# A change to a kernel

A Trainium2 kernel in raw Bass. Each change is traced through the code before it is run; then its result is given, and at the end why.

## The inputs

From the reference program:

~~~python
D_MODEL = 2048
BATCH = 1
SEQ = 256
DEPTH = 1
HEAD_DIM = 128
DIL_GROUPS = ((128, 1), (512, 4), (2048, 16))
HEADS_PER_DIL_GROUP = 4
N_HEADS_A = HEADS_PER_DIL_GROUP * len(DIL_GROUPS)
N_HEADS_B = 4
WIDTH_A = N_HEADS_A * HEAD_DIM
WIDTH_B = N_HEADS_B * HEAD_DIM
A_OUT = HEADS_PER_DIL_GROUP * HEAD_DIM
D_IN = 3 * WIDTH_A + 3 * WIDTH_B + 2 * D_MODEL
D_FF = 5632
CONV_WIDTH = 3
PLE_DIM = 256
BLOCK = 128
RMS_EPS = 1e-6
ALIBI_MAX = 8.0
N_Q_HEADS = 16
N_KV_HEADS = 2
HEAD_DIM_2 = 64
Q_PER_KV = N_Q_HEADS // N_KV_HEADS
WINDOW = 128
ATTN_WIDTH = N_Q_HEADS * HEAD_DIM_2
KV_WIDTH = N_KV_HEADS * HEAD_DIM_2
SSM_GROUP = 16
SSM_GROUPS = 32
SSM_WIDTH = SSM_GROUP * SSM_GROUPS
SSM_STATE = 64
DT_MIN = 0.001
DT_MAX = 0.1
IN_COLS = ATTN_WIDTH + 2 * KV_WIDTH + SSM_WIDTH + 2 * D_MODEL
NEG_BIG = -1e30
_drawn_inputs = setup_inputs
def setup_inputs(seed=0):
    out = dict(first_inputs(seed))
    for name, value in second_inputs(seed + 1).items():
        if name != "x":
            out[name + "_2"] = value
    return out
def setup_inputs(seed=0):
    import zlib
    import numpy as np
    out = dict(_drawn_inputs(seed))
    spreads = {}
    factors = {'conv_b': 6.741,
     'attn_norm_g_2': 8.0,
     'b_in_2': 8.0,
     'attn_sinks_2': 8.0,
     'ssm_a_re_2': 64.0,
     'ssm_a_im_2': 64.0,
     'ssm_log_dt_2': 64.0,
     'ssm_b_re_2': 64.0,
     'ssm_b_im_2': 64.0,
     'ssm_c_re_2': 64.0,
     'ssm_c_im_2': 64.0,
     'b_glu_2': 8.0,
     'ffn_norm_g_2': 5.733,
     'conv_b_2': 8.0,
     'final_norm_g_2': 7.775}
    for name, (base, spread) in spreads.items():
        noise = np.random.default_rng([zlib.crc32(name.encode()), seed]).standard_normal(out[name].shape)
        drawn = base * np.exp(spread * noise) if base else spread * noise
        out[name] = __import__('jax').numpy.asarray(drawn.astype(out[name].dtype))
    for name, factor in factors.items():
        out[name] = (out[name] * factor).astype(out[name].dtype)
    return out
~~~

## The kernel

This version passes the check below. Parts that the changes do not touch are left out, as marked.

~~~python
import math
from contextlib import ExitStack
import numpy as np
import concourse.bass as bass
from concourse import mybir
F32 = mybir.dt.float32
F32R = mybir.dt.float32r
I32 = mybir.dt.int32
ALU = mybir.AluOpType
ACT = mybir.ActivationFunctionType
AX = mybir.AxisListType
P = 128
TOK = 256
D = 2048
DT = D // P
FF = 5632
FT = FF // P
# ... lines 18 to 25 left out
QA, KA, VA, QB, KB, VB, GATE_A, GATE_B = 0, 12, 24, 36, 40, 44, 48, 64
# ... lines 27 to 61 left out
class Stage:
    def __init__(self, name, slots, bodies, x, x_ready, evac):
        self.name, self.slots, self.bodies = name, slots, bodies
        self.x, self.x_ready, self.evac = x, x_ready, evac
        self.crossed, self.spare, self.late, self.hi_first = (), None, {}, None
        self.written_out, self.left_first = 1, 0
        self.banks, self.lag = None, 1
        self.pieces = [-(-kt // PIECE_KT) for _, _, kt, _ in slots]
        self.ppb = sum(self.pieces)
        assert self.ppb % RING == 0
    def walk(self, first):
        crossed = self.crossed if first else ()
        return list(crossed) + [(s, j) for s, n in enumerate(self.pieces) for j in range(n) if (s, j) not in crossed]
    def through(self, i, s):
        if isinstance(i, int) and i == 0:
            return max(n for n, (at, _) in enumerate(self.walk(True)) if at == s) + 1
        return i * self.ppb + sum(self.pieces[:s + 1])
def place(stages):
    piece = group = 0
    done = {"act": 0, "dve": 0}
    owner, before, last = [], [], {}
    for st in stages:
        st.piece0, st.group0, st.evac0 = piece, group, done[st.evac]
# ... lines 85 to 94 left out
    for st in stages:
        st.owner, st.before = owner, before
    return piece, group
def build(nc, a, out):
    with ExitStack() as ctx:
        def sb(name, shape, dt=F32, scope=ctx):
            return scope.enter_context(nc.sbuf_tensor(name, shape, dt))
        def sem(name):
            return ctx.enter_context(nc.semaphore(name))
        hT = sb("hT", [P, DT, TOK])
        with ExitStack() as scope:
            m2T = sb("m2T", [P, DT, TOK], scope=scope)
        act_hi = sb("act_hi", [P, DT, TOK], F32R)
# ... lines 108 to 121 left out
        pT = sb("pT", [P, 2, TOK])
        rstd = sb("rstd", [P, TOK])
        small_c = sb("small_c", [P, 2])
        half_b = sb("half_b", [P, PROJ2 - GATE_AT])
        sinks = sb("sinks", [P, HEADS_2])
        ssm, ssm_i = sb("ssm", [P, 30, STATE_TILES]), sb("ssm_i", [P, STATE_TILES], I32)
# ... lines 128 to 134 stand in the diff
        def param(name, j):
            return par[:, PAR[name][0] + j:PAR[name][0] + j + 1]
        def param_at(name, j):
            return par[:, bass.ds(PAR[name][0] + j, 1)]
        ident, ones, tri = table("ident"), table("ones"), table("tri")
        ONES_AT = TAB["ones"][0]
        def over(kept, *buffers):
# ... lines 142 to 147 left out
        T = TOK
# ... lines 149 to 153 left out
        mT, eT, tmp, sg, sq_x = over(
# ... lines 155 to 157 left out
        pooled = lambda n: n - (n > 2)
# ... lines 159 to 163 left out
        p_hi, p_lo = over(2 * FT * T, ("p_hi", [P, 2, T], F32R), ("p_lo", [P, 2, T], F32R))
# ... lines 165 to 171 left out
        vtok = tab[:, 2 * BLK:2 * BLK + T].rearrange("p (k c) -> p k c", k=2)
        turn_t = tab[:, 2 * BLK + T:2 * BLK + 3 * T].rearrange("p (k t) -> p k t", k=2)
        x2_hi, x2_lo, glu_v, glu_g = over(
            PROJ2 * T, ("x2_hi", [P, 16, T], F32R), ("x2_lo", [P, 16, T], F32R), ("glu_v", [P, 4, T]), ("glu_g", [P, 4, T]))
# ... lines 176 to 181 stand in the diff
        ps_o = ctx.enter_context(nc.psum_tensor("ps_o", [P, 512], F32))
        ps_n = ctx.enter_context(nc.psum_tensor("ps_n", [P, 512], F32))
        x_landed = [sem(f"x_landed{i}") for i in range(4)]
        par_landed, tab_landed, p_landed = sem("par_landed"), sem("tab_landed"), sem("p_landed")
# ... lines 186 to 189 left out
        piece_used = sem("piece_used")
        evacuated = {"act": sem("evac_act"), "dve": sem("evac_dve")}
        x_hi_ready = sem("x_hi_ready")
        split_ready = sem("split_ready")
        f_ready = sem("f_ready")
        consts, halved = sem("consts"), sem("halved")
        gained = sem("gained")
        resid_ready = sem("resid_ready")
# ... lines 198 to 203 stand in the diff
        gates_open = sem("gates_open")
        gated, gated_hi = sem("gated"), sem("gated_hi")
        biased_ready = sem("biased_ready")
# ... lines 207 to 228 left out
        def cols(w, kt, x0, step, at=0):
            return (a[w], lambda i: i * (step // G * P) + at // G * P, kt, x0)
        def main_x(first):
            return lambda j: (split_ready, first + j + 1)
        act_x, f_x, p_x = (act_hi, act_lo), (f_hi, f_lo), (p_hi, p_lo)
# ... lines 234 to 240 stand in the diff
        sum_split = at
        STORES = ((0, 1), (1, 1), (2, 2), (4, 4), (8, 4), (12, 2), (14, 1), (15, 1))
        tiles = lambda w, ts: [cols(w, 16, 0, 0, t * P) for t in ts]
        branch1 = [s for k in range(2) for s in
                   (cols("w_branch_a", 4, 0, 2 * G, k * G), cols("w_branch_b", 4, 4, 2 * G, k * G))]
        branch2 = [s for k in range(4) for s in
                   (cols("w_branch_attn_2", 8, 0, 4 * G, k * G), cols("w_branch_ssm_2", 4, 12, 4 * G, k * G))]
        pair = lambda w: [cols(w, 16, 0, 2 * G), cols(w, 16, 0, 2 * G, G)]
        quad = lambda w, kt: [cols(w, kt, 0, 4 * G, k * G) for k in range(4)]
        st_in = Stage("in", pair("w_in"), QB // 4, act_x, main_x(SPLIT["mix"]), "dve")
        st_mix = Stage("mix", tiles("w_in", range(QB, QB + 36, 2)), 1, act_x, None, "dve")
        st_rest = Stage("rest", [cols("w_in", 16, 0, 2 * G, (QB + 36) * P), cols("w_in", 16, 0, 2 * G, (QB + 38) * P)],
                        2, act_x, None, "dve")
        st_branch = Stage("branch", branch1, 4, (y_hi, y_lo), lambda j: (split_ready, SPLIT["y1"] + 2), "dve")
        st_out = Stage("out", pair("w_out"), 4, act_x, main_x(SPLIT["merged"]), "act")
        st_up = Stage("up", [cols("w_up", 16, 0, 2 * G, at) for at in (0, FF, G, FF + G)], 11, act_x,
# ... lines 257 to 263 stand in the diff
        st_glu = Stage("glu", [cols("w_glu_2", 4, 8, 0, k * G) for k in range(4)], 1, (x2_hi, x2_lo),
                       lambda j: (split_ready, SPLIT["ssm_y"] + 1), "act")
        st_in2c = Stage("in2c", tiles("w_in_2", ORDER_2[21:]), 1, act_x, None, "dve")
        st_branch2 = Stage("branch2", branch2, 2, (x2_hi, x2_lo), lambda j: (split_ready, SPLIT["ssm"] + 1), "dve")
        st_out2 = Stage("out2", pair("w_out_2"), 4, act_x, main_x(SPLIT["merged2"]), "dve")
# ... lines 269 to 275 stand in the diff
        st_in.crossed, st_in.spare, st_in.written_out, st_in.hi_first = ACROSS, ps_a, 2, 0
        st_in.late = {13: [(0, 0)], 14: [(0, 1)], 15: [(1, 0)]}
        st_up.crossed, st_up.spare, st_up.hi_first = ACROSS, ps_a, 8
# ... lines 279 to 285 stand in the diff
        place(stages)
        def bodies(eng, st, body):
            end = st.bodies - st.left_first
            for i in range(st.written_out):
# ... lines 290 to 295 left out
        def bank_of(st, i, s):
            if st.spare and isinstance(i, int) and i == 0 and s < 2:
                return st.spare[s]
            if st.banks is not None:
                kind, n = st.banks[s % len(st.banks)]
                return (bank if kind == "bank" else ps_t)[n]
            return bank[(st.group0 + s) % 2]
        def with_epilogue(eng, st, piece, epilogue, beside=None, carried=None, carry_at=None, ahead=0, late=None):
# ... lines 304 to 331 left out
        def _(sp):
            sp.dma_start(par[:, 0:DT], a["params"][:, 0:DT]).then_inc(first_landed, 16)
            for st in stages:
                def states(n):
# ... lines 336 to 351 left out
                    for m in which(at_rot, STATE_TILES, n):
                        if m >= ROT_RING:
                            sp.wait_ge(x_ready, m - ROT_RING + 1)
                            sp.wait_ge(x_im_ready, m - ROT_RING + 1)
                        sp.wait_ge(rot_kept[m % 2], 16 * (m // 2 + 1))
                        sp.dma_start(rot[:, m % ROT_RING, :, :].rearrange("p i t -> p (i t)"), rot_dram[m, :, :]
                                     ).then_inc(rot_landed[m % ROT_RING], 16)
                    for m in which(at_stack, STATE_TILES, n):
                        if m < 2:
                            continue
                        sp.wait_ge(u_split, m // 8 + 1)
                        if m >= STATE_RING:
                            sp.wait_ge(v_ready, m - STATE_RING + 1)
                        stack_u(sp, m)
                def matrices(n):
                    for c in which(lambda c: at_chunk(c) - 3, 4, n):
                        sp.wait_ge(piece_used, st_down.piece0)
                        if c:
                            sp.wait_ge(b_split, c)
                        sp.dma_start(b_raw[0:96, :, :], a["bc_pad"][0:96, 4 * c:4 * c + 4, 0:TOK]).then_inc(b_raw_landed, 16)
                    if n == 20:
                        sp.dma_start(c_raw[:, :, :], a["bc_pad"][:, :, TOK:]).then_inc(c_raw_landed, 16)
                def body(i, first, st=st):
                    at_row = [col(i) if isinstance(i, int) else sp.snap(col(i)) for _, col, _, _ in st.slots]
                    for at, (s, j) in enumerate(st.walk(first)):
# ... lines 377 to 380 left out
                        if not (first and st.piece0 + at < RING):
                            sp.wait_ge(lo_ready, q - RING + 1)
                            sp.sem_inc(slots_freed, 1)
# ... lines 384 to 390 left out
                        if st is st_in and first and 1 <= at < 4:
                            if at == 1:
                                sp.wait_ge(x_landed[0], 16)
                            sp.dma_start(hT[:, 4 * at:4 * at + 4, :], a["xT"][:, 4 * at:4 * at + 4, :]
                                         ).then_inc(x_landed[at], 16)
                        if st is st_in and first and at == 4:
                            sp.dma_start(ones, a["tables"][:, ONES_AT:]).then_inc(ones_landed, 16)
                        if st is st_in and isinstance(i, int) and i == 1 and at == 2:
# ... lines 399 to 404 stand in the diff
            for n, (t, k) in enumerate(STORES):
                if n % 2 == 0:
                    sp.wait_ge(split_ready, at + n + 1)
                    sp.dma_start(out[:, t:t + k, :], hT[:, t:t + k, :]).then_inc(stored, 16)
            sp.wait_ge(stored, 16 * len(STORES))
        @block.tensor
        def _(pe):
            def mm(o, l, r, start, stop):
                return pe.matmul(o, l, r, start=start, stop=stop, skip_group_check=True)
            def stream(st, beside=None, inside=None):
                xh, xl = st.x
                def body(i, first):
                    for at, (s, j) in enumerate(st.walk(first)):
                        _, _, kt, x0 = st.slots[s]
                        ps = bank_of(st, i, s)
                        if j == 0 and isinstance(i, int):
                            before = st.before[st.group0 + i * len(st.slots) + s]
                            if before is not None:
                                eng, n = st.owner[before]
                                pe.wait_ge(evacuated[eng], n)
                        elif j == 0:
                            behind = 2 if st.banks is None else len(st.banks)
                            pe.wait_ge(evacuated[st.evac], st.evac0 + i * len(st.slots) + s + 1 - behind)
# ... lines 428 to 430 left out
                        if first and s == 0 and st.hi_first is not None:
# ... lines 432 to 435 left out
                            for t in range(n):
                                if t % 2 == 0:
                                    pe.wait_ge(x_hi_ready, st.hi_first + 2 * j + t // 2 + 1)
# ... lines 439 to 465 left out
                        if apart and j == st.pieces[s] - 1:
                            pe.wait_ge(lo_ready, q + 1)
                            for c in range(2):
# ... lines 469 to 476 left out
                                last.then_inc(piece_used if c else left_ready, 1)
# ... lines 478 to 493 left out
                        last.then_inc(piece_used, 1)
# ... lines 495 to 499 left out
            def sum_squares(n):
                if n == 0:
                    pe.wait_ge(ones_landed, 16)
                if n == 2:
                    pe.wait_ge(quarters_added, 1)
                    mm(ps_n[:, 0:TOK], ones, eT[:, 0, :], True, False)
                    mm(ps_n[:, 0:TOK], ones, eT[:, 1, :], False, True).then_inc(sum_ready, 1)
                    return
                if n in COLUMNS:
                    for k in range(3):
# ... lines 510 to 516 stand in the diff
                        for t in range(2):
                            last = mm(ps_n[:, t:t + 1], sq[:, t * P:(t + 1) * P], ones[:, 0:1], k == 0 and t == 0, k == 2)
                    last.then_inc(sum_ready, 1)
                    return
                pe.wait_ge(sq_used, 8 * pooled(n) + 7)
                mm(ps_n[:, 0:TOK], ones, sq_sum(n)[:, 0, :], True, False)
                pe.wait_ge(sq_ready, 8 * pooled(n) + 8)
                mm(ps_n[:, 0:TOK], ones, sq_slot(n, 1)[:, 0, :], False, False)
                mm(ps_n[:, 0:TOK], ones, sq_slot(n, 1)[:, 1, :], False, True).then_inc(sum_ready, 1)
            def spread_columns(n):
                pe.wait_ge(factors_ready, COLUMNS.index(n) + 1)
                for t in range(2):
                    last = mm(ps_n[:, TOK + t * P:TOK + (t + 1) * P], col[:, t:t + 1].to_broadcast([P, P]), ident, t == 0, t == 1)
                last.then_inc(spread, 1)
            def idle(n):
                for _ in range(n):
                    mm(ps_o[:, 0:TOK], ones, table("distw")[:, 0:TOK], True, True)
# ... lines 534 to 543 left out
            def mixer_1(n):
                if n == 4:
                    pe.wait_ge(evacuated["dve"], st_mix.evac0)
# ... lines 547 to 657 left out
            for _ in range(12):
                mm(ps_n[:, 0:TOK], rstd[:, 0:P], rstd[:, :], True, True)
            stream(st_in, sums_beside(0))
            pe.wait_ge(tab_landed, 16)
            stream(st_mix, None, mixer_1)
# ... lines 663 to 675 stand in the diff
            stream(st_glu)
            stream(st_in2c)
            stream(st_branch2)
            stream(st_out2)
# ... lines 680 to 685 left out
        def _(act):
            def hi(st):
                def piece(i, j, s):
# ... lines 689 to 691 left out
                    act.wait_ge(raw_landed[k], 16 * (st.piece0 // RING + j // RING + 1) + i * (16 * st.ppb // RING))
                    if not (isinstance(i, int) and q < RING):
                        act.wait_ge(piece_used, q - RING + 1)
                    act.activation(w_hi[:, k, 0:n, :], w_raw[:, k, 0:n, :], ACT.Copy).then_inc(hi_ready, 1)
                return piece
            def ahead(st, pieces):
                for at in pieces:
                    hi(st)(0, at, st.walk(True)[at][0])
            def stream(st, epilogue=None, beside=None, carried=None, carry_at=None, ahead=0, late=None):
                return with_epilogue(act, st, hi(st), epilogue, beside, carried, carry_at, ahead, late)
            def whole(st, i, s):
                act.wait_ge(piece_used, st.piece0 + st.through(i, s))
            def square(n, j, k, src):
# ... lines 705 to 714 stand in the diff
                    act.activation(dst[:, bass.ds(2 * pair, 2), :], ps, ACT.Copy).then_inc(evacuated["act"], 1)
                return ep
            def square_residual(st, n, done, done0):
                def ep(i, s):
                    pair = i * len(st.slots) + s
                    act.wait_ge(done, done0 + pair + 1)
                    square(n, pair, s % 2, hT[:, bass.ds(2 * pair, 2), :])
                return ep
            def root(n):
                act.wait_ge(sum_ready, n + 1)
                if n in COLUMNS:
                    act.activation(col, ps_n[:, 0:2], ACT.Sqrt, bias=eps[:, 0:1], scale=1.0 / D).then_inc(std_ready, 1)
                    return
                act.activation(rstd[:, :], ps_n[:, 0:TOK], ACT.Sqrt, bias=eps[:, 0:1],
                               scale=1.0 / D).then_inc(std_ready, 1)
# ... lines 730 to 736 stand in the diff
                if n == 0 and c == 0:
                    act.wait_ge(first_landed, 16)
# ... lines 739 to 745 stand in the diff
                for t in range(4 * c, 4 * c + 4):
                    if n == 2 and t == 4 * c + 2:
                        act.wait_ge(resid_ready, 2 * c + 2)
# ... lines 749 to 754 stand in the diff
                        round_up(n, piece)
                    if n == 0 and 4 <= piece < 11:
                        for j in ((0, 1) if piece == 4 else (piece - 3,)):
                            square(n, j, j % 2, hT[:, 2 * j:2 * j + 2, :])
# ... lines 759 to 761 left out
            def open_gates(st):
                def ep(i, s):
# ... lines 764 to 766 left out
                    act.wait_ge(evacuated["dve"], st_mix.evac0 + n + 1)
# ... lines 768 to 770 left out
            def round_gated(st):
                def ep(i, s):
                    if s % 2 == 1 or isinstance(i, int) and i == 0 and s == 0:
                        return
                    pair = i * 2 + s // 2 - 1
                    act.wait_ge(gated, pair + 1)
                    act.activation(act_hi[:, bass.ds(2 * pair, 2), :], proj1[:, bass.ds(GATE_A + 2 * pair, 2), :],
                                   ACT.Copy, scale=0.5).then_inc(gated_hi, 1)
                return ep
            def add_bias(st):
                def ep(i, s):
                    tile = ORDER_2[{st_in2: 0, st_in2b: 20, st_in2c: 21}[st] + s]
                    gate = tile >= GATE_AT
                    act.wait_ge(evacuated["dve"], st.evac0 + s + 1)
# ... lines 785 to 831 left out
            def mixer_2(n, last_ple):
# ... lines 833 to 841 left out
                if n in (10, 30):
                    pair = n // 30
# ... lines 844 to 861 left out
                for h in which(lambda h: at_head(h) + LEAD + 6, HEADS_2, n):
                    act.wait_ge(p_turned, 8 + h + 1)
                    act.activation(pT2_buf, ps_t[1][:, 0:BLK], ACT.Copy).then_inc(pt_kept, 1)
                for h in which(lambda h: at_head(h) + LEAD + 3, HEADS_2, n):
# ... lines 866 to 868 left out
                    act.activation(b[:, P:BLK], b[:, P:BLK], ACT.Copy, scale=small2[:, o + 11:o + 12]).then_inc(p_norm, 1)
                for h in which(lambda h: at_head(h) + LEAD + 8, HEADS_2, n):
                    if h % 2:
                        act.wait_ge(o_ready, 8 + h // 2 + 1)
                        act.activation(proj2[:, Q2 + h // 2, :], ps_n[:, 0:TOK], ACT.Copy).then_inc(o_kept, 1)
            def gelu_gate(st, base, func):
                def ep(i, s):
# ... lines 876 to 878 left out
                    act.wait_ge(evacuated["dve"], st.evac0 + 2 * i + 1)
# ... lines 880 to 883 left out
            act.dma_start(hT[:, 0:4, :], a["xT"][:, 0:4, :]).then_inc(x_landed[0], 16)
# ... lines 885 to 889 left out
            last = stream(st_rest, open_gates(st_rest), None, last)
            stream(st_branch, round_gated(st_branch), None, last)
            def last_gated(piece):
                if piece == 1:
# ... lines 894 to 900 stand in the diff
            act.wait_ge(sq_used, 8 * pooled(1) + 6)
            act.activation(sq_slot(1, 1)[:, 0, :], ps[:, 0:TOK], ACT.Square).then_inc(left_squared, 1)
            whole(st_out, end, 1)
# ... lines 904 to 916 stand in the diff
                        act.activation(eT[:, x, :], hT[:, x, :], ACT.Square).then_inc(quarter_squared, 1)
                if piece == 13:
                    root(2)
            last = stream(st_up, gelu_gate(st_up, 0, ACT.Gelu_apprx_tanh), beside_up, ahead=4)
            def scan_tables(n):
                for c in which(at_chunk, 4, n):
# ... lines 923 to 925 left out
                    act.activation(b_new[0:96, :, :], b_raw[0:96, :, :], ACT.Copy).then_inc(b_rounded, 1)
# ... lines 927 to 932 left out
                for m in which(at_store, STATE_TILES, n):
                    act.wait_ge(rot_ready, m + 1)
                    act.activation(rot_new[:, m % 2, NEG_SIN, :], rot_new[:, m % 2, SIN, :], ACT.Copy,
                                   scale=-1.0).then_inc(negated, 1)
                    act.wait_ge(negated, m + 1)
                    act.dma_start(rot_dram[m, :, :], rot_new[:, m % 2, :, :].rearrange("p i t -> p (i t)")
# ... lines 939 to 955 stand in the diff
                if not (isinstance(i, int) and n == 0):
                    act.wait_ge(ple_used, n)
                act.activation(sg[:, :, :], bank_of(st_gate, i, s)[:, :].rearrange("p (c t) -> p c t", c=2),
                               ACT.Sigmoid).then_inc(evacuated["act"], 1)
# ... lines 960 to 972 left out
            def glu(i, s):
                whole(st_glu, i, s)
                dst, func = (glu_v, ACT.Identity) if s < 2 else (glu_g, ACT.Sigmoid)
# ... lines 976 to 979 left out
                last.then_inc(evacuated["act"], 1)
# ... lines 981 to 986 left out
            def square_and_weigh(i, s):
                square_6(i, s)
                act.drain()
                pair = i * len(st_down2.slots) + s
# ... lines 991 to 996 left out
            act.wait_ge(sq_used, 8 * pooled(6) + 6)
            act.wait_ge(left_added, 1)
            act.activation(sq_slot(6, 1)[:, 0, :], hT[:, 14, :], ACT.Square).then_inc(left_squared, 1)
            act.wait_ge(evacuated["dve"], st_down2.evac0 + 8)
            act.activation(sq_slot(6, 1)[:, 1, :], hT[:, 15, :], ACT.Square).then_inc(sq_ready, 1)
# ... lines 1002 to 1006 left out
            for n, (t, k) in enumerate(STORES):
                if n % 2:
                    act.wait_ge(split_ready, sum_split + n + 1)
                    act.dma_start(out[:, t:t + k, :], hT[:, t:t + k, :]).then_inc(stored, 16)
        @block.vector
        def _(dve):
# ... lines 1013 to 1021 left out
            def ahead(st, pieces):
                for at in pieces:
                    lo(st)(0, at, st.walk(True)[at][0])
            def stream(st, epilogue=None, beside=None, carried=None, carry_at=None, ahead=0):
                return with_epilogue(dve, st, lo(st), epilogue, beside, carried, carry_at, ahead)
            def whole(st, i, s):
                dve.wait_ge(piece_used, st.piece0 + st.through(i, s))
            def split(src, hi, lo):
# ... lines 1030 to 1039 stand in the diff
                dve.drain()
            over_tokens = rstd[:, :].unsqueeze(1).to_broadcast([P, 2, TOK])
            def round_off(n, c):
                rounded = {0: 0, 2: 8, 3: 16, 4: 24, 5: 32}[n] + 2 * c
                gain = {0: "g_mix_pre", 2: "g_ffn_pre", 3: None, 4: "attn_norm_g_2", 5: "ffn_norm_g_2"}[n]
                if gain is None:
                    x = slice(4 * c, 4 * c + 4)
                    dve.wait_ge(x_hi_ready, rounded + 2)
                    dve.tensor_tensor(act_lo[:, x, :], hT[:, x, :], act_hi[:, x, :].bitcast(F32),
                                      ALU.subtract).then_inc(split_ready, 1)
                    return
                for t in range(4 * c, 4 * c + 4):
                    if t % 2 == 0:
                        dve.wait_ge(x_hi_ready, rounded + t % 4 // 2 + 1)
                    last = dve.scalar_tensor_tensor(out=act_lo[:, t, :], in0=hT[:, t, :], scalar=param(gain, t),
                                                    in1=act_hi[:, t, :].bitcast(F32), op0=ALU.mult, op1=ALU.subtract)
                last.then_inc(split_ready, 1)
            def round_off_beside(n, ahead=None):
                def beside(piece):
                    if piece < 3:
                        if ahead and piece < 2:
                            ahead(piece + 2)
                        round_off(n, piece + 1)
                    if piece == 7 and n != 3:
# ... lines 1064 to 1071 stand in the diff
                    dve.tensor_tensor(t, src[:, x, :], over, ALU.mult)
                    dve.drain()
                    dve.tensor_tensor(hT[:, x, :], hT[:, x, :], t, ALU.add).then_inc(resid_ready, k // 2)
            def scaled_to(st, dst, pair0=0):
                def ep(i, s):
                    whole(st, i, s)
                    t = (pair0 + i * len(st.slots) + s) * 2
                    dve.tensor_tensor(dst[:, bass.ds(t, 2), :],
                                      bank_of(st, i, s)[:, :].rearrange("p (c t) -> p c t", c=2),
                                      over_tokens, ALU.mult).then_inc(evacuated["dve"], 1)
# ... lines 1082 to 1250 left out
            def mixer_2(n):
# ... lines 1252 to 1258 left out
                if n in (9, 30):
                    pair = n // 30
# ... lines 1261 to 1363 left out
            def gated_sum_1(i, s):
# ... lines 1365 to 1368 left out
                pair = i * 2 + s // 2
# ... lines 1370 to 1397 left out
            def scaled_pairs(st, at):
                def ep(i, s):
                    whole(st, i, s)
                    t = ORDER_2[at + s]
                    dve.tensor_tensor(proj2[:, t:t + 2, :], bank_of(st, i, s)[:, :].rearrange("p (c t) -> p c t", c=2),
                                      over_tokens, ALU.mult).then_inc(evacuated["dve"], 1)
                return ep
            def ffn(st, base, w, b, tiles, value_conv):
                def ep(i, s):
# ... lines 1407 to 1409 left out
                    pair = ps[:, :].rearrange("p (c t) -> p c t", c=2)
# ... lines 1411 to 1413 left out
                    if s == 0:
                        conv(gate_y, ps, w, b, 2 * i, tiles).then_inc(evacuated["dve"], 1)
                        return
                    if value_conv:
                        conv(val_y, ps, w, b, 2 * i + FT, tiles).then_inc(evacuated["dve"], 1)
# ... lines 1419 to 1421 left out
                    else:
                        dve.tensor_tensor(val_y[:, :, :], pair, over_tokens, ALU.mult).then_inc(evacuated["dve"], 1)
# ... lines 1424 to 1427 left out
                    split(val_y[:, :, :], f_hi[:, bass.ds(2 * i, 2), :], f_lo[:, bass.ds(2 * i, 2), :]).then_inc(f_ready, 1)
                return ep
            def add_to_residual(st):
                def ep(i, s):
                    whole(st, i, s)
                    h = hT[:, bass.ds((i * len(st.slots) + s) * 2, 2), :]
                    dve.tensor_tensor(h, h, bank_of(st, i, s)[:, :].rearrange("p (c t) -> p c t", c=2),
                                      ALU.add).then_inc(evacuated["dve"], 1)
# ... lines 1436 to 1441 stand in the diff
                dve.drain()
                dve.tensor_tensor(h, h, sg[:, :, :], ALU.add).then_inc(ple_used, 1)
            dve.memset(rstd[:, :], 0.0).then_inc(zeros, 1)
# ... lines 1445 to 1458 left out
            at_b = PAR["b_in_2"][0] + GATE_AT
            dve.tensor_scalar(half_b[:, :], par[:, at_b:at_b + PROJ2 - GATE_AT], 0.5, None, ALU.mult).then_inc(halved, 1)
            last = stream(st_mix, scaled_to(st_mix, proj1, QB // 2), mixer_1, last)
# ... lines 1462 to 1477 stand in the diff
                    round_off(2, 2)
                if piece == 5:
                    normed(mT, 0, 3)
# ... lines 1481 to 1488 left out
                if piece == 9:
                    dve.tensor_tensor(eT[:, 0:4, :], eT[:, 0:4, :], eT[:, 8:12, :], ALU.add)
                    dve.drain()
                    dve.tensor_tensor(eT[:, 0:2, :], eT[:, 0:2, :], eT[:, 2:4, :], ALU.add).then_inc(quarters_added, 1)
# ... lines 1493 to 1495 left out
            def beside_down(n):
                if n == 8:
                    dve.wait_ge(p_landed, 16)
                    dve.drain()
                    split(pT[:, :, :], p_hi[:, :, :], p_lo[:, :, :]).then_inc(split_ready, 1)
# ... lines 1501 to 1507 left out
                    output_matrices(n - 31)
                if n in (39, 42):
                    turn_tables((n - 39) // 3)
# ... lines 1511 to 1525 stand in the diff
                    fed(1)
                if piece == 1:
                    round_off(3, 1)
# ... lines 1529 to 1540 left out
            split(proj2[:, U2:U2 + 4, :], x2_hi[:, 8:12, :], x2_lo[:, 8:12, :]).then_inc(split_ready, 1)
            def beside_glu(piece):
                if piece in (1, 3):
# ... lines 1544 to 1546 left out
                    split(proj2[:, Q2 + 4 * c:Q2 + 4 * c + 4, :], x2_hi[:, 4 * c:4 * c + 4, :],
                          x2_lo[:, 4 * c:4 * c + 4, :]).then_inc(split_ready, 1)
            stream(st_glu, None, beside_glu, last)
            def gate_glu(piece):
                if piece == 2:
                    dve.wait_ge(evacuated["act"], st_glu.evac0 + 4)
                    dve.tensor_tensor(glu_v[:, :, :], glu_v[:, :, :], glu_g[:, :, :], ALU.mult)
                    dve.drain()
                    split(glu_v[:, :, :], x2_hi[:, 12:16, :], x2_lo[:, 12:16, :]).then_inc(split_ready, 1)
# ... lines 1556 to 1580 left out
        def _(pool):
            def add_squares(n, then=None):
                for j in range(7):
# ... lines 1584 to 1586 left out
                    else:
                        pool.wait_ge(sq_used, 8 * pooled(n) + j)
# ... lines 1589 to 1624 left out
            def add_gained(n, src, gain, st, beside=None):
                def scale(j):
                    pool.wait_ge(evacuated["act"], st.evac0 + j + 1)
                    for t in (2 * j, 2 * j + 1):
                        last = pool.tensor_scalar(src[:, t, :], src[:, t, :], param(gain, t), None, ALU.mult)
                    last.then_inc(gained, 1)
                    if beside:
# ... lines 1632 to 1643 stand in the diff
            for n in (5, 6):
                add_squares(n)
def tables():
    t = np.zeros((P, TAB_COLS), np.float32)
# ... lines 1648 to 1651 left out
        at, n = TAB[name]
# ... lines 1653 to 1666 left out
        at, n = PAR[name]
# ... lines 1668 to 1710 left out
~~~

## The check

Each version is built for the chip and then run in the instruction-level simulator with its race detector on. The run must end, and the outputs must be finite and agree with the reference within bounds. A version can fail by a data race, a semaphore race, a deadlock, NaN or inf, wrong values, a read of memory that it has not written, or a refusal by the build. The simulator fills memory that was never written with NaN and refuses most reads of bytes that still belong to an earlier tile.

## Change 1, to the kernel above

~~~diff
--- before.py
+++ after.py
@@ -128,7 +128,7 @@
         col = sb("col", [P, 8])[:, 0:2]
         half_bias = lambda j: half_b[:, j:j + 1]
         eps, one = small_c[:, 0:1], small_c[:, 1:2]
-        COLUMNS = (1, 6)
+        COLUMNS, APART = (1, 3, 6), (1, 6)
         def table(name):
             at, n = TAB[name]
             return tab[:, at:at + n]
@@ -176,6 +176,7 @@
         rot_dram = nc.dram_tensor("rot_kept", (STATE_TILES, P, 3 * TOK), F32, kind="Internal").ap()
         b_dram = nc.dram_tensor("b_kept", (STATE_TILES, 96, TOK), F32, kind="Internal").ap()
         c_dram = nc.dram_tensor("c_kept", (P, STATE_TILES * 64), F32, kind="Internal").ap()
+        e_dram = nc.dram_tensor("e_kept", (P, 8 * TOK), F32, kind="Internal").ap()
         bank = [ctx.enter_context(nc.psum_tensor(f"bank{i}", [P, 512], F32)) for i in range(2)]
         ps_a = [ctx.enter_context(nc.psum_tensor(f"ps_a{i}", [P, 512], F32)) for i in range(2)]
         ps_t = [ctx.enter_context(nc.psum_tensor(f"ps_t{i}", [P, 512], F32)) for i in range(2)]
@@ -198,6 +199,8 @@
         sq_ready, sq_used = sem("sq_ready"), sem("sq_used")
         sum_ready, std_ready = sem("sum_ready"), sem("std_ready")
         factors_ready, spread = sem("factors_ready"), sem("spread")
+        factors_kept, normalized = sem("factors_kept"), sem("normalized")
+        e_kept, e_landed = sem("e_kept"), sem("e_landed")
         left_ready, left_added, left_squared = sem("left_ready"), sem("left_added"), sem("left_squared")
         quarter_squared, quarters_added = sem("quarter_squared"), sem("quarters_added")
         gate_act = sem("gate_act")
@@ -234,7 +237,7 @@
         G = GROUP
         SPLIT = {}
         at = 0
-        for name, n in (("mix", 4), ("y1", 2), ("merged", 4), ("ffn", 4), ("ple_in", 1), ("ple_gate", 4),
+        for name, n in (("mix", 4), ("y1", 2), ("ple_a", 1), ("merged", 4), ("ffn", 4), ("ple_in", 1), ("ple_gate", 4),
                         ("mix2", 4), ("ssm_y", 1), ("attn2", 2), ("ssm", 1), ("merged2", 4), ("ffn2", 4)):
             SPLIT[name] = at
             at += n
@@ -257,7 +260,9 @@
                       main_x(SPLIT["ffn"]), "dve")
         st_up.banks, st_up.lag = (("bank", 0), ("bank", 1), ("turn", 0), ("turn", 1)), 2
         st_down = Stage("down", quad("w_down", FT), 2, f_x, lambda j: (f_ready, 2 * j + 2), "act")
-        st_ple = Stage("ple", quad("w_ple_in", 2), 2, p_x, main_x(SPLIT["ple_in"]), "act")
+        st_ple_a = Stage("ple_a", quad("w_ple_in", 2), 1, p_x, main_x(SPLIT["ple_a"]), "act")
+        st_ple = Stage("ple", [cols("w_ple_in", 2, 0, 0, (4 + k) * G) for k in range(4)], 1, p_x,
+                       main_x(SPLIT["ple_in"]), "act")
         st_gate = Stage("ple_gate", pair("w_ple_gate"), 4, act_x, main_x(SPLIT["ple_gate"]), "act")
         st_in2 = Stage("in2", tiles("w_in_2", ORDER_2[:20]), 1, act_x, main_x(SPLIT["mix2"]), "dve")
         st_in2b = Stage("in2b", tiles("w_in_2", ORDER_2[20:21]), 1, act_x, None, "dve")
@@ -269,7 +274,7 @@
         st_up2 = Stage("up2", [cols("w_up_2", 16, 0, G, FF), cols("w_up_2", 16, 0, G)], 22, act_x,
                        main_x(SPLIT["ffn2"]), "dve")
         st_down2 = Stage("down2", quad("w_down_2", FT), 2, f_x, lambda j: (f_ready, 22 + 2 * j + 2), "dve")
-        stages = [st_in, st_mix, st_rest, st_branch, st_out, st_up, st_down, st_ple, st_gate,
+        stages = [st_in, st_mix, st_rest, st_branch, st_out, st_ple_a, st_up, st_down, st_ple, st_gate,
                   st_in2, st_in2b, st_glu, st_in2c, st_branch2, st_out2, st_up2, st_down2]
         for st in (st_up, st_gate, st_up2):
             st.crossed = CROSSED
@@ -279,7 +284,6 @@
         st_up.late = {13: [(0, 0)], 15: [(0, 1)]}
         st_down.written_out = 2
         st_out.left_first = st_down2.left_first = 1
-        st_ple.written_out, st_ple.late = 2, {g + 3: [(g // 4, g % 4)] for g in range(5)}
         st_gate.crossed, st_gate.spare, st_gate.written_out, st_gate.hi_first = ACROSS, ps_t, 2, 16
         st_up2.spare, st_up2.written_out = ps_t, 2
         st_in2.crossed, st_in2.spare, st_in2.hi_first = ACROSS, ps_t, 24
@@ -399,6 +403,10 @@
                             sp.dma_start(par[:, DT:], a["params"][:, DT:]).then_inc(par_landed, 16)
                         if st is st_in and isinstance(i, int) and i == 1 and at == 5:
                             sp.dma_start(tab[:, 0:ONES_AT], a["tables"][:, 0:ONES_AT]).then_inc(tab_landed, 16)
+                        if st is st_gate and first and at == 2:
+                            sp.wait_ge(e_kept, 16)
+                            sp.wait_ge(piece_used, st_ple.piece0)
+                            sp.dma_start(eT[:, 0:8, :].rearrange("p k t -> p (k t)"), e_dram).then_inc(e_landed, 16)
                         if st is st_mix and at == 0:
                             sp.dma_start(pT[:, :, :], a["pT"]).then_inc(p_landed, 16)
                 bodies(sp, st, body)
@@ -510,7 +518,10 @@
                         if k == 0:
                             pe.wait_ge(sq_used, 8 * pooled(n) + 7)
                         if k == 1:
-                            pe.wait_ge(left_squared, COLUMNS.index(n) + 1)
+                            if n in APART:
+                                pe.wait_ge(left_squared, APART.index(n) + 1)
+                            else:
+                                pe.wait_ge(sq_ready, 8 * pooled(n) + 8)
                         if k == 2:
                             pe.wait_ge(sq_ready, 8 * pooled(n) + 8)
                         sq = sq_slot(n, 1)[:, k - 1, :] if k else sq_sum(n)[:, 0, :]
@@ -663,13 +674,12 @@
             stream(st_rest)
             stream(st_branch)
             stream(st_out)
-            sum_squares(1)
-            idle(1)
-            spread_columns(1)
-            idle(5)
+            stream(st_ple_a, lambda piece: sum_squares(1) if piece == 0 else None,
+                   lambda piece: spread_columns(1) if piece == 0 else None)
             stream(st_up, sums_beside(2))
             stream(st_down)
-            stream(st_ple, lambda piece: sum_squares(3) if piece == 0 else None)
+            stream(st_ple, lambda piece: sum_squares(3) if piece == 0 else None,
+                   lambda piece: spread_columns(3) if piece == 0 else None)
             stream(st_gate)
             stream(st_in2, None, mixer_2)
             stream(st_in2b)
@@ -705,10 +715,10 @@
                 if not (n == 0 and isinstance(j, int) and j < 2):
                     act.wait_ge(sq_used, 8 * pooled(n) + j - 1)
                 act.activation(sq_slot(n, k), src, ACT.Square).then_inc(sq_ready, 1)
-            def copy_to(st, dst, norm=None):
+            def copy_to(st, dst, norm=None, pair0=0):
                 def ep(i, s):
                     whole(st, i, s)
-                    pair = i * len(st.slots) + s
+                    pair = i * len(st.slots) + s + pair0
                     ps = bank_of(st, i, s)[:, :].rearrange("p (c t) -> p c t", c=2)
                     if norm is not None:
                         square(norm, pair, s % 2, ps)
@@ -730,7 +740,7 @@
             def round_up(n, c):
                 ready, st, gain = {0: ((x_landed[c], 16), st_in, "g_mix_pre"),
                                    2: ((resid_ready, 2 * c + 1), st_up, "g_ffn_pre"),
-                                   3: ((resid_ready, 8 + 2 * c + 2), st_gate, None),
+                                   3: ((resid_ready, 8 + (2 * c + 2 if c else 1)), st_gate, None),
                                    4: ((ple_used, 2 * c + 2), st_in2, "attn_norm_g_2"),
                                    5: ((evacuated["dve"], st_out2.evac0 + 2 * c + 2), st_up2, "ffn_norm_g_2")}[n]
                 act.wait_ge(*ready)
@@ -739,7 +749,12 @@
                 if n in (4, 5):
                     act.wait_ge(piece_used, st.piece0 - 3 + c)
                 elif n:
-                    act.wait_ge(piece_used, (st_down if n == 3 else st).piece0)
+                    act.wait_ge(piece_used, (st_down if n == 3 else st_ple_a).piece0)
+                if gain is None and c == 0:
+                    for t in (0, 2):
+                        act.wait_ge(resid_ready, 8 + t // 2 + 1)
+                        act.activation(act_hi[:, t:t + 2, :], hT[:, t:t + 2, :], ACT.Copy).then_inc(x_hi_ready, 1)
+                    return
                 if gain is None:
                     act.activation(act_hi[:, 4 * c:4 * c + 4, :], hT[:, 4 * c:4 * c + 4, :], ACT.Copy).then_inc(x_hi_ready, 2)
                     return
@@ -749,6 +764,9 @@
                     last = act.activation(act_hi[:, t, :], hT[:, t, :], ACT.Copy, scale=param(gain, t))
                     if t % 2:
                         last.then_inc(x_hi_ready, 1)
+            def keep_factors(n):
+                act.wait_ge(spread, COLUMNS.index(n) + 1)
+                act.activation(rstd[:, :], ps_n[:, TOK:], ACT.Copy).then_inc(factors_kept, 1)
             def norm_beside(n):
                 def beside(piece):
                     if piece < 4:
@@ -894,7 +912,7 @@
                     round_gated(st_branch)(st_branch.bodies, 0)
             last = stream(st_out, copy_to(st_out, mT, 1), last_gated)
             act.preload_act_table(ACT.Sqrt)
-            ahead(st_up, range(3))
+            ahead(st_ple_a, range(3))
             end = st_out.bodies - 1
             ps = bank_of(st_out, end, 1)
             act.wait_ge(left_ready, 1)
@@ -904,13 +922,27 @@
             act.activation(sq_slot(1, 1)[:, 1, :], ps_t[1][:, TOK:], ACT.Square).then_inc(sq_ready, 1)
             act.activation(mT[:, 14, :], ps[:, 0:TOK], ACT.Copy)
             act.activation(mT[:, 15, :], ps_t[1][:, TOK:], ACT.Copy).then_inc(evacuated["act"], 1)
+            ahead(st_ple_a, (3,))
+            ahead(st_up, (0,))
             root(1)
+            ple_a_copy = copy_to(st_ple_a, eT)
+            ple_a_copy(0, 0)
+            keep_factors(1)
+            ahead(st_up, (1,))
+            ple_a_copy(0, 1)
+            round_up(2, 0)
+            ahead(st_up, (2,))
+            ple_a_copy(0, 2)
             ahead(st_up, (3,))
-            round_up(2, 0)
+            ple_a_copy(0, 3)
+            act.wait_ge(evacuated["act"], st_ple_a.evac0 + 4)
+            act.dma_start(e_dram, eT[:, 0:8, :].rearrange("p k t -> p (k t)")).then_inc(e_kept, 16)
             round_up(2, 1)
             def beside_up(piece):
                 if piece in (5, 7):
                     round_up(2, (piece - 1) // 2)
+                if piece == 7:
+                    act.wait_ge(e_kept, 16)
                 if piece in (7, 8):
                     for c in (2 * piece - 14, 2 * piece - 13):
                         x = slice(4 * c, 4 * c + 4)
@@ -939,17 +971,20 @@
                                   ).then_inc(rot_kept[m % 2], 16)
             last = stream(st_down, copy_to(st_down, m2T, 3), scan_tables, last)
             act.preload_act_table(ACT.Sqrt)
-            ple_copy = copy_to(st_ple, eT)
-            stream(st_ple, ple_copy, lambda piece: root(3) if piece == 4 else None, last, 2)
-            ple_copy(1, 1)
+            ple_copy = copy_to(st_ple, eT, None, 4)
+            stream(st_ple, None, None, last, 2)
             ahead(st_gate, (0,))
+            root(3)
+            ple_copy(0, 0)
+            keep_factors(3)
+            ahead(st_gate, (1,))
+            ple_copy(0, 1)
             round_up(3, 0)
-            ahead(st_gate, (1,))
-            ple_copy(1, 2)
             ahead(st_gate, (2,))
-            ple_copy(1, 3)
+            ple_copy(0, 2)
+            ahead(st_gate, (3,))
+            ple_copy(0, 3)
             round_up(3, 1)
-            ahead(st_gate, (3,))
             def ple(i, s):
                 whole(st_gate, i, s)
                 n = i * 2 + s
@@ -1030,10 +1065,12 @@
                 dve.tensor_copy(hi, src)
                 dve.drain()
                 return dve.tensor_tensor(lo, src, hi.bitcast(F32), ALU.subtract)
-            def root(n):
+            def root(n, between=None):
                 dve.wait_ge(std_ready, n + 1)
                 if n in COLUMNS:
                     dve.reciprocal(col, col).then_inc(factors_ready, 1)
+                    if between:
+                        between()
                     dve.wait_ge(spread, COLUMNS.index(n) + 1)
                     return
                 dve.reciprocal(rstd[:, :], rstd[:, :])
@@ -1064,8 +1101,13 @@
                         root(n)
                 return beside
             def normed(src, n, c, parts=1):
+                if c:
+                    x = slice(4 * c, 4 * c + 4)
+                    dve.wait_ge(normalized, 6 * n + 2 * c)
+                    dve.tensor_tensor(hT[:, x, :], hT[:, x, :], src[:, x, :], ALU.add).then_inc(resid_ready, 2)
+                    return
                 k = 4 // parts
-                over = (rstd[:, :] if n else ps_n[:, TOK:]).unsqueeze(1).to_broadcast([P, k, TOK])
+                over = ps_n[:, TOK:].unsqueeze(1).to_broadcast([P, k, TOK])
                 for at in range(0, 4, k):
                     x, t = slice(4 * c + at, 4 * c + at + k), tmp[:, c % 2, at:at + k, :]
                     dve.wait_ge(gained, 8 * n + 2 * c + (at + k) // 2)
@@ -1436,6 +1478,8 @@
                 return ep
             def ple(i, s):
                 n = i * 2 + s
+                if isinstance(i, int) and n == 0:
+                    dve.wait_ge(e_landed, 16)
                 dve.wait_ge(evacuated["act"], st_gate.evac0 + n + 1)
                 h = hT[:, bass.ds(2 * n, 2), :]
                 dve.tensor_tensor(sg[:, :, :], sg[:, :, :], eT[:, bass.ds(2 * n, 2), :], ALU.mult)
@@ -1462,16 +1506,20 @@
             dve.wait_ge(ob_kept, HEADS_B)
             split(proj1[:, QA:QA + 4, :], y_hi[:, 0:4, :], y_lo[:, 0:4, :]).then_inc(split_ready, 1)
             split(proj1[:, QB:QB + 4, :], y_hi[:, 4:8, :], y_lo[:, 4:8, :]).then_inc(split_ready, 1)
+            dve.wait_ge(p_landed, 16)
+            split(pT[:, :, :], p_hi[:, :, :], p_lo[:, :, :]).then_inc(split_ready, 1)
             last = stream(st_rest, scaled_to(st_rest, proj1, QB // 2 + 18), None, last)
             last = stream(st_branch, gated_sum_1, None, last)
             stream(st_out, None, lambda piece: gated_low(7, True) if piece == 2 else None, last, 0)
-            ahead(st_up, range(3))
-            root(1)
+            stream(st_ple_a)
+            root(1, lambda: ahead(st_up, (0,)))
             normed(mT, 0, 0, 2)
             round_off(2, 0)
+            ahead(st_up, (1,))
             normed(mT, 0, 1)
+            ahead(st_up, (2,))
+            round_off(2, 1)
             ahead(st_up, (3,))
-            round_off(2, 1)
             normed(mT, 0, 2)
             def beside_up(piece):
                 if piece == 4:
@@ -1511,15 +1559,11 @@
             last = stream(st_down, None, beside_down, last)
             def fed(c):
                 normed(m2T, 1, c)
-            def beside_ple(piece):
-                if piece == 4:
-                    root(3)
-                if piece == 6:
-                    fed(0)
-            stream(st_ple, None, beside_ple)
+            stream(st_ple)
+            root(3, lambda: ahead(st_gate, (0,)))
+            normed(m2T, 1, 0, 2)
             for k in range(2):
                 dve.wait_ge(rot_kept[k], 16 * (STATE_TILES // 2))
-            ahead(st_gate, (0,))
             round_off(3, 0)
             def beside_gate(piece):
                 if piece == 0:
@@ -1632,12 +1676,21 @@
                         beside(j)
                 add_squares(n, scale)
             add_squares(0)
+            def normalize(n, src):
+                pool.wait_ge(factors_kept, n + 1)
+                pool.drain()
+                over = rstd[:, :].unsqueeze(1).to_broadcast([P, 2, TOK])
+                for pair in range(2, 8):
+                    x = src[:, 2 * pair:2 * pair + 2, :]
+                    pool.tensor_tensor(x, x, over, ALU.mult).then_inc(normalized, 1)
             add_gained(1, mT, "g_mix_post", st_out)
+            normalize(0, mT)
             def turned(j):
                 first, end = {2: (0, 5), 3: (5, 10), 4: (10, 16)}.get(j, (0, 0))
                 for n in range(first, end):
                     rotations(n)
             add_gained(3, m2T, "g_ffn_post", st_down, turned)
+            normalize(1, m2T)
             add_squares(4, lambda j: pool.memset(cz[:, :, :, :], 0.0).then_inc(cz_zero, 1) if j == 6 else None)
             for n in range(STATE_TILES):
                 imaginary(n)
~~~

### Trace

1. Hunks, in order.
 - `COLUMNS` gains 3; `APART` is (1, 6).
 - `e_dram` is [P, 8*TOK], with new semaphores `factors_kept`, `normalized`, `e_kept` and `e_landed`.
 - `SPLIT` gains "ple_a" before "merged". `w_ple_in` is cut into `st_ple_a` (columns 0 to 3) and `st_ple` (4 to 7). The `st_ple` unroll and late list go.
 - SP reloads `eT[:, 0:8]` at gate piece 2.
 - PE: `sum_squares` waits differently for n = 3; sums and spreads for 1 and 3 run beside and inside the ple stages.
 - ACT: `copy_to` gets `pair0`; `round_up` gets new waits and a half-by-half n = 3 start; `keep_factors` copies `ps_n[:, TOK:]` to `rstd`; e is spilled.
 - DVE: `root` gets `between`; `normed` with c > 0 only adds; `p` is split early.
 - Pool: `normalize` scales pairs 2 to 7.

2. Weight coverage. `quad("w_ple_in", 2)` with one body takes at = 0, G, 2G, 3G. The new list takes 4G to 7G. Each group makes two tiles, so `eT` tiles 0 to 7 and then, with `pair0` 4, tiles 8 to 15. All 16 tiles are produced. Each slot is one piece, so ppb is 4, as before.

3. `split_ready`. Mix gives 4 and y1 gives 2, so `SPLIT["ple_a"]` is 6 and PE waits for 7. DVE issues the two y splits, then `split(pT...)`, the seventh increment, before `st_rest`. Merged then starts at 7 and waits for 8. The old split at `beside_down` n = 8 stays and feeds "ple_in". It rewrites `p_hi` only after `st_ple_a` has been used. `pT` is loaded at `st_mix` and DVE waits for `p_landed`.

4. Does the early `p_hi` destroy something live? It sits at `2 * FT * T`, i.e. 88 tiles in, while proj1 ends at tile 80 (GATE_B + 16). The placement of `y_hi`, `y_lo` and `mT` is in left-out lines. If `y_lo` or `mT` reached tiles 88 to 91, the branch or ple_a's product would be damaged. The printed lines do not decide it. `eT` and `tmp` were already live beside `p_hi` in the old `st_ple`, so those two are separate.

5. Ring progress around ple_a, taking RING as 4. ACT rounds ple_a 0 to 2, then the left half, then piece 3 after `whole(st_out, end, 1)`. Up piece 0 needs ple_a piece 0 used. PE can run piece 0 once `st_out` is evacuated and `p` is split. Sum 1 needs `left_squared` and `sq_ready`, both issued before. ACT then runs `root(1)`, DVE takes the reciprocal, and PE spreads. This ends in a cycle only if the spread at piece 0 comes before that piece's `piece_used`, or before the sum. The order of `beside` and `inside` in `stream` is left out, so it stays unproved.

6. Continue. Ple_a piece 2 needs its bank evacuated by `ple_a_copy(0, 0)`, piece 3 by `ple_a_copy(0, 1)`. ACT does copy 0, up 1, copy 1, `round_up(2, 0)`, then up 2, which needs ple_a 2 used. That is satisfied. `round_up(2, 0)` needs `resid_ready` 1, then 2, from DVE's c = 0 additions, which need `spread` 1 and `gained`. Up 3 needs ple_a 3. `round_up(2, 1)` waits for 3; DVE's c = 1 addition makes 4 after `normalized` 2, which Pool gives after `factors_kept` 1. No cycle appears.

7. Counts of the post-norm. Pool increments `normalized` 6 per norm. n = 0 waits for 2, 4, 6; n = 1 for 8, 10, 12. `resid_ready` gets 1 + 1 + 2 + 2 + 2 = 8 per norm. For n = 3, `round_up` c = 0 waits for 9 and 10, c = 1 for 12. `x_hi_ready` still gets two for c = 0, so `round_off` sees 18.

8. Buffer `m2T` was freed before `act_hi` was allocated, so they may share bytes. `round_up(3, 0)` writes tiles 0 and 1 after `resid_ready` 9, when DVE has read those `m2T` tiles. For tiles 4 to 7 it waits for 12, after Pool's product and DVE's read. The half-by-half wait closes this.

9. `rstd`. `keep_factors(1)` overwrites the first norm's factors after all `st_rest` readers have led into `st_out`. `root(2)` overwrites it only after its sum, which needs all of `hT`, hence all six Pool products. `keep_factors(3)` comes after up's readers fed down. `root(4)` follows the gate stage, in which `normed` c = 3 runs. Pool waits for `factors_kept` and drains; its operands are SBUF.

10. `ps_n`. After `spread`, ACT's `keep_factors` and DVE's `normed` c = 0 both read `ps_n[:, TOK:]`, and no wait orders them. The Trainium skill's page on PSUM says such reads by two engines on one bank and quadrant collide on silicon. Both only read, so no bytes change and a memory race detector would need a bank rule for reads to object. This remains a real risk for B. Later PE writes of `ps_n` come after both readers through x readiness and Pool.

11. The e spill. ACT waits for its fourth ple_a evacuation, then stores `eT[:, 0:8]`. The squares overwrite `eT` at piece 7, after `act.wait_ge(e_kept, 16)`. The f writes follow through the quarter sums. The reload waits for `e_kept` and `piece_used` at `st_ple.piece0`, so down has finished reading f. ACT's second half writes tiles 8 to 15, disjoint. DVE's `ple` waits for `e_landed` at n = 0.

12. Columns for n = 3. The indices are 1:0, 3:1, 6:2, and all the printed waits use `COLUMNS.index`. `left_squared` uses `APART`, giving 1 and 2. For k = 1, n = 3 waits for both last squares. `col` is rewritten only after the earlier spread has read it.

13. The `st_ple` end. The positional 2 is `carry_at`, so ACT evacuates down's last group at piece 2. PE can wait there for sum 3, since ACT's hi pieces 2 and 3 need only down's pieces used. DVE finishes all lo pieces before `root(3)`. ACT's gate pieces 1, 2, 3 need ple 1, 2, 3, with copies 0 and 1 issued in time. `fed(1)` follows Pool's products and releases `round_up(3, 1)`.

14. Weighing. No printed line gives a definite failure. The open places are the concurrent `ps_n` reads, the unseen overlay beside `p_hi`, and the unseen order of `beside` and `inside`. The riskiest new access is the reload of `eT[:, 0:8]` over former f bytes, closed by `sp.wait_ge(piece_used, st_ple.piece0)` and the `e_landed` wait. The forecast is a pass, with a data race or bank conflict as the leading alternative.

Verdict before the run: it passes the check (chance of passing: 70 in 100).

### Result

The version failed with a data race.

~~~text
PsumBankConflict: PSUM bank conflict (core 0): DVE READ(ps_n) and the earlier Activation READ(ps_n) both use PSUM bank 7, partitions 0-31, and nothing orders them: the earlier instruction is Activation instruction #344 and engine DVE is only synchronized with Activation instructions through #342.
Prior Instruction I-18338 : ACT Activation wait:S[spread]>=1 out=[dt.float32@rstd_set:[[256, 128], [1, 256]]] in=[dt.float32@ps_n_set+256:[[512, 128], [1, 256]], 0, 1, 0] func=ActivationFunctionType.Copy  update:S[factors_kept]++1
Current Instruction I-21145 : DVE TensorTensor wait:S[gained]>=1 out=[dt.float32@tmp_set:[[2048, 128], [1, 512]]] in=[dt.float32@mT_set:[[4096, 128], [1, 512]], dt.float32@ps_n_set+256:[[512, 128], [0, 2], [1, 256]]] op=AluOpType.mult 
~~~

## Trying a fix

Step 10 found it: Activation #344 is `keep_factors(1)` (`spread` >= 1), and DVE's `gained` >= 1 is `normed(mT, 0, 0, 2)`; DVE knows Activation only through #342. A repair must order these bank 7 reads or take one of them off the bank, for n = 3 too: wait for `factors_kept`, then read `rstd`.

~~~diff
--- before.py
+++ after.py
@@ -1108,5 +1108,6 @@
                     return
                 k = 4 // parts
-                over = ps_n[:, TOK:].unsqueeze(1).to_broadcast([P, k, TOK])
+                dve.wait_ge(factors_kept, n + 1)
+                over = rstd[:, :].unsqueeze(1).to_broadcast([P, k, TOK])
                 for at in range(0, 4, k):
                     x, t = slice(4 * c + at, 4 * c + at + k), tmp[:, c % 2, at:at + k, :]
~~~

Both norms now leave `ps_n[:, TOK:]` to ACT alone, and `factors_kept` n + 1 orders DVE's read of `rstd` after its write. ACT needs only the spread and ple copy 0 before it, whose low pieces DVE has already made, so no cycle appears. `root(2)` overwrites `rstd` after `resid_ready` has covered DVE's reads. The unseen overlay beside `p_hi`, or another later fault that this one hid, remains the main risk. Chance of passing: 77 in 100.

The patched version passed the check.

The pass confirms that waiting for `factors_kept` and reading `rstd` clears the conflict at the first norm; the patched version was not run on a chip. The patch cures the fault and adds no more order than those reads need. It gives up the overlap of DVE's first product with ACT's copy. The single edit also covers `normed(m2T, 1, 0, 2)`, which never failed in a run of its own. The overlay beside `p_hi` caused no failure.

## Why change 1 failed

The rule comes from the message and the Trainium skill's PSUM page: two engines may not access one PSUM bank and quadrant at once, reads against reads included. Waiting on the same producer, here PE's `spread`, does not order two readers. Before the change, DVE's `normed` was the only reader of the spread half in the printed lines, and it took `rstd` for n = 1. On a chip the harm comes if the reads overlap: the page reports `PSUM_COLLISION`, and mostly wrong data for colliding readers.

The trace in hindsight. Step 10 found the exact pair, and rightly called it a real risk, but it discounted it with "Both only read, so no bytes change and a memory race detector would need a bank rule for reads to object." That bank rule was available: the PSUM page that step 10 cites includes two readers and says that they mostly get wrong data, so "no bytes change" is no comfort.

Step 14 then said "No printed line gives a definite failure", while listing the same reads as an open place. The missing order was certain from `dve.wait_ge(spread, ...)` and `act.wait_ge(spread, ...)`, whatever the timing. `gained` follows ACT's evacuation of `st_out`, which precedes `keep_factors`, so it orders nothing here.

Step 14 also named the `eT` reload as the riskiest new access, though step 11 had found waits that close the reload and step 10 none that orders the two reads. The counts in step 7 (8 for `resid_ready`, 6 for `normalized`) hold on a recount, and the patched version keeps them.

To carry over. When a change gives a second engine a read of a PSUM bank in a 32-partition quadrant that another engine already reads, look for a wait, or a chain of waits, that orders one read after the other; two engines that each wait only on the same producer are unordered, and two reads count as a conflict.
